# A change to a kernel

A Trainium2 kernel in raw Bass. Each change is traced through the code before it is run; then its result is given, and at the end why.

## The inputs

From the reference program:

~~~python
D_MODEL = 1024
BATCH = 1
SEQ = 512
DEPTH = 2
CHUNK = 64
N_A_LAYERS = DEPTH // 2
N_B_LAYERS = DEPTH - N_A_LAYERS
A_HEADS = 8
A_DQK = D_MODEL // 16
A_DV = D_MODEL // 8
A_QK = A_HEADS * A_DQK
A_V = A_HEADS * A_DV
A_IN = 2 * A_QK + 2 * A_V + 2 * A_HEADS
B_HEADS = 16
B_DH = D_MODEL // B_HEADS
B_DIM = B_HEADS * B_DH
LEFT_CHUNKS = 8
BAND = (LEFT_CHUNKS + 1) * CHUNK
MAX_REL = 256
N_REL = 2 * MAX_REL + 1
D_FF = -(-8 * D_MODEL // (3 * 256)) * 256
EPS = 1e-6
NEG_INIT = -1e30
DEPTH_2 = 1
HEAD_DIM = 64
DA_HEADS = 4
DA_QK = DA_HEADS * 2 * HEAD_DIM
DA_V = DA_HEADS * 2 * HEAD_DIM
NA_HEADS = 8
NA_W = NA_HEADS * HEAD_DIM
GRID_W = 64
NA_ROWS = 8
NA_COLS = 16
Q_BLOCK = 128
D_FF_2 = int(math.ceil(8 * D_MODEL / 3 / 256) * 256)
IN_COLS = 2 * DA_QK + DA_V + 3 * NA_W + 2 * D_MODEL
NEG = -1e30
_drawn_inputs = setup_inputs
def setup_inputs(seed=0):
    out = dict(first_inputs(seed))
    for name, value in second_inputs(seed + 1).items():
        if name != "x":
            out[name + "_2"] = value
    return out
def setup_inputs(seed=0):
    import zlib
    import numpy as np
    out = dict(_drawn_inputs(seed))
    spreads = {}
    factors = {'b_rel_bias': 3.807,
     'kv_norm_g': 3.245,
     'lambda_q1_2': 8.0,
     'subln_w_2': 3.631,
     'rpb_2': 4.007,
     'post_mix_w_2': 3.373,
     'pre_ffn_w_2': 3.435,
     'post_ffn_w_2': 4.84}
    for name, (base, spread) in spreads.items():
        noise = np.random.default_rng([zlib.crc32(name.encode()), seed]).standard_normal(out[name].shape)
        drawn = base * np.exp(spread * noise) if base else spread * noise
        out[name] = __import__('jax').numpy.asarray(drawn.astype(out[name].dtype))
    for name, factor in factors.items():
        out[name] = (out[name] * factor).astype(out[name].dtype)
    return out
~~~

## The kernel

This version passes the check below. Parts that the changes do not touch are left out, as marked.

~~~python
import math
from contextlib import ExitStack
import concourse.bass as bass
from concourse import mybir
F32 = mybir.dt.float32
F32R = mybir.dt.float32r
ACT = mybir.ActivationFunctionType
ALU = mybir.AluOpType
P = 128
S = 512
D = 1024
DT = D // P
TT = S // P
# ... lines 14 to 16 left out
B_HEADS, DH = 16, 64
# ... lines 18 to 22 left out
NA_HEADS, NA_ROWS, NA_COLS, GRID_W = 8, 8, 16, 64
NEG = -1e30
LN_EXP = "natural_log_exp_and_others"
LAMBDA_INIT = 0.8 - 0.6 * math.exp(0.0)
SCALE = DH ** -0.5
UP = 1.0 / SCALE
SLOT = 8 * 256
(MIX0, FFN0, KVN, MIX1, FFN1, FINAL, PREMIX, POSTMIX, PREFFN, POSTFFN) = (8 * i for i in range(10))
GHEAD, BGATE2, SUBLN, NGAIN = 80, 88, 104, 105
# ... lines 32 to 38 left out
def plan():
    st = {}
    def add(name, kind, blocks, kt=DT, squares=False):
        st[name] = Stage(name, kind, blocks, kt)
        st[name].squares = squares
# ... lines 44 to 104 left out
        last = self.first + len(self.blocks)
# ... lines 106 to 118 left out
def build(nc, x, a_w_in, a_b_gate, a_g_head, a_w_out, b_w_q, b_rel_bias, b_w_o, kv_norm_g, w_kv,
# ... lines 120 to 122 left out
    st = plan()
# ... lines 124 to 127 left out
    with ExitStack() as ctx:
        def sem(name):
            return ctx.enter_context(nc.semaphore(name))
        def sb(name, shape, dt=F32):
            return ctx.enter_context(nc.sbuf_tensor(name, shape, dt))
        ident = sb("ident", [P, P])
        ones = sb("ones", [P, P])
        gains = sb("gains", [P, NGAIN + DT])
        ss = sb("ss", [P, S])
        rs = sb("rs", [P, S])
        rowmax = sb("rowmax", [P, P])
        rowsum = sb("rowsum", [P, P])
# ... lines 140 to 145 stand in the diff
        wh = sb("wh", [P, 2, SLOT], F32R)
        wl = sb("wl", [P, 2, SLOT], F32R)
        res = sb("res", [P, DT, S])
        xh = sb("xh", [P, DT, S], F32R)
        xl = sb("xl", [P, DT, S], F32R)
        KB = 1024
        region_base = nc.sbuf_base
        sb("region", [P, 104 * KB // 4])
        def at(name, kb, shape, dt=F32):
            return nc.alloc_sbuf_tensor_at(name, shape, dt, offset=region_base + int(kb * KB))
        work = at("work", 64, [P, 4, S])
# ... lines 157 to 164 left out
        xin = at("xin", 0, [P, TT, D])
# ... lines 166 to 169 left out
        gload = at("gload", 72, [P, P])
        lrow = at("lrow", 75, [1, 4, DH])
# ... lines 172 to 178 left out
        hq = at("hq", 68, [P, 2, S])
        wg = at("wg", 73, [P, DT, 16])
# ... lines 181 to 186 stand in the diff
        lf = at("lf", 80, [A_HEADS, S])
        gb = at("gb", 82, [A_HEADS, S])
# ... lines 189 to 218 left out
        psum = ctx.enter_context(nc.psum_tensor("psum", [P, 8, S], F32))
        ext_dram = nc.dram_tensor("ext_scratch", [B_HEADS, EXT], F32, kind="Internal").ap()
        rp_dram = nc.dram_tensor("rp_scratch", [NA_HEADS * 15, RPW], F32, kind="Internal").ap()
        w_loaded = [sem("w_loaded0"), sem("w_loaded1")]
        w_hi, w_lo = sem("w_hi"), sem("w_lo")
        mm_done = sem("mm_done")
        block_out = sem("block_out")
        n_hi, n_lo = sem("n_hi"), sem("n_lo")
        norm_sum = sem("norm_sum")
        norm_root, norm_rs, ss_zero = sem("norm_root"), sem("norm_rs"), sem("ss_zero")
        sq_src, tile_sq, ss_added = sem("sq_src"), sem("tile_sq"), sem("ss_added")
        tile_sq2, ss2_added, fin_step, fin_root, fin_res = (
            sem(n) for n in ("tile_sq2", "ss2_added", "fin_step", "fin_root", "fin_res"))
# ... lines 232 to 238 stand in the diff
        rpt_in, rpt_ready = [sem("rpt_in0"), sem("rpt_in1")], sem("rpt_ready")
        const = sem("const")
        gain_t, gain_out, gain_ready = sem("gain_t"), sem("gain_out"), sem("gain_ready")
        xt_done, xt_out = sem("xt_done"), sem("xt_out")
        wg_hi, wg_lo, g_done, g_step, g_act = sem("wg_hi"), sem("wg_lo"), sem("g_done"), sem("g_step"), sem("g_act")
        gf_in, u_t, u_ready = sem("gf_in"), sem("u_t"), sem("u_ready")
        lam_step, lam_exp, lam_mm = sem("lam_step"), sem("lam_exp"), sem("lam_mm")
        o_step, o_ready = sem("o_step"), sem("o_ready")
        a_gn, a_floor, a_gm, a_s, a_d, a_mask, a_p = (
            sem(n) for n in ("a_gn", "a_floor", "a_gm", "a_s", "a_d", "a_mask", "a_p"))
        a_den, a_abs, a_max, a_lnd, a_r, a_hs, a_sq, a_ss, a_ln, a_t, a_f, a_y, a_hi, a_lo = (
            sem(n) for n in ("a_den", "a_abs", "a_max", "a_lnd", "a_r", "a_hs", "a_sq", "a_ss", "a_ln", "a_t", "a_f",
                             "a_y", "a_hi", "a_lo"))
        s_done, s_biased, s_exp, s_inv, s_prob = (sem(n) for n in ("s_done", "s_biased", "s_exp", "s_inv", "s_prob"))
        t_done, t_out, pv_done, y_hi, y_lo = (sem(n) for n in ("t_done", "t_out", "pv_done", "y_hi", "y_lo"))
        d_sq, d_ss, d_ln, d_rs, d_full, absd_ready, absd_scaled = (
# ... lines 255 to 261 stand in the diff
        b_stream = Stream(st, ["B_v0", "B_k1", "B_q1", "B_v1", "B_k2", "B_q2", "B_v2", "B_k3", "B_q3", "B_v3",
                               "B_outA"], B_RATE)
# ... lines 264 to 276 left out
        def _(sp):
# ... lines 278 to 340 left out
            def load_one(s, name, i):
                load(s, name, (i // 2) if s.blocks > 1 else 0, (s.b0 + i) % 2)
# ... lines 343 to 352 left out
            def load_c_stream():
# ... lines 354 to 356 left out
                for s, i in c_stream.blocks:
# ... lines 358 to 360 left out
                    load_one(s, s.name, i)
            def load_stage(name):
                s = st[name]
                if s.blocks == 1:
                    load_one(s, name, 0)
                    return
                with nc.sync.Fori(0, s.blocks // 2) as j:
# ... lines 368 to 394 stand in the diff
                elif name == "B_v0":
                    load_b_stream()
# ... lines 397 to 401 left out
            for t in range(TT):
                sp.wait_ge(ot_out, 2 * (t + 1))
                sp.dma_start(out_t[:, t, :], result[:, t, :]).then_inc(stored, 16)
            sp.wait_ge(stored, 16 * TT)
# ... lines 406 to 457 left out
        def _(act):
            def split(pair, b, par, n, merges=0):
                act.wait_ge(w_loaded[par], (pair + 1) * 32 + merges * 16)
                if not isinstance(b, int) or b >= 2:
                    act.wait_ge(mm_done, b - 1)
                nc.scalar.copy(wh[:, par, 0:n], stage[:, par, 0:n]).then_inc(w_hi, 1)
            def part_hi(which, t, src):
                n, hi, lo, gain = SPLIT[which]
                nc.scalar.activation(hi[:, bass.ds(t, 1), :], src, ACT.Identity,
                                     scale=gains[:, bass.ds(t + gain, 1)]).then_inc(n_hi, 1)
            def outputs(name, b, i, par):
                two = st[name].kind != "down"
                act.wait_ge(block_out, b + 1)
                for a in range(2 if two else 1):
# ... lines 472 to 478 stand in the diff
                        part_hi(name, t, tile)
                    if name == "down01":
                        nc.scalar.activation(x2h[:, bass.ds(t, 1), :], tile, ACT.Identity,
                                             scale=gains[:, bass.ds(t + MIX1, 1)]).then_inc(q_hi, 1)
                    nc.scalar.activation(work[:, buf:buf + 1, :], tile, ACT.Square).then_inc(tile_sq, 1)
                    if name == "down21":
                        nc.scalar.activation(post[:, bass.ds(t, 1), :], tile, ACT.Identity,
                                             scale=gains[:, bass.ds(t + POSTFFN, 1)]).then_inc(post_ready, 1)
                    if name == "down11":
                        nc.scalar.activation(work[:, 2 + par:3 + par, :], tile, ACT.Square,
                                             scale=gains[:, bass.ds(t + FINAL, 1)]).then_inc(tile_sq2, 1)
# ... lines 490 to 499 left out
            def merge_epilogue(j, par):
                act.wait_ge(m_in, j + 1)
                nc.scalar.activation(work[:, 2 * par, :], work[:, 2 * par, :], ACT.Sigmoid,
                                     bias=gains[:, bass.ds(j + BGATE2 + DT, 1)]).then_inc(m_sig, 1)
                nc.scalar.activation(za[:, bass.ds(j, 1), :], za[:, bass.ds(j, 1), :], ACT.Sigmoid,
                                     bias=gains[:, bass.ds(j + BGATE2, 1)]).then_inc(m_sig, 1)
# ... lines 506 to 536 left out
            def gate_logarithm(b):
# ... lines 538 to 543 left out
                act.wait_ge(o_step, 3 * c + 1)
                nc.scalar.activation(otmp[:, :, :], otmp[:, :, :], ACT.Exp, scale=-1.0).then_inc(o_step, 1)
                act.wait_ge(o_step, 3 * c + 2)
# ... lines 547 to 557 stand in the diff
                act.wait_ge(g_step, 3)
                nc.scalar.activation(lf[:, :], lf[:, :], ACT.Exp, scale=-1.0).then_inc(g_act, 1)
                act.wait_ge(g_act, 2)
                nc.scalar.activation(lf[:, :], lf[:, :], ACT.Ln, bias=1.0).then_inc(g_act, 1)
                split_of(3)
                act.wait_ge(g_step, 9)
                nc.scalar.copy(gmx[:, :], gm[:, :]).then_inc(g_act, 1)
                nc.scalar.copy(gnx[:, :], gn[:, :]).then_inc(g_act, 1)
                act.wait_ge(u_t, 1)
                nc.scalar.copy(ut[:, :, :], psum[:, 6, 0:TT * A_HEADS].rearrange("p (t h) -> p t h", t=TT)
# ... lines 568 to 571 left out
                for s in range(len(A_RATE)):
# ... lines 573 to 592 left out
                    if j == 1 and p < A_PAIRS:
                        if p >= 1:
                            act.wait_ge(a_den, 2 * p)
                        for t in range(TT):
                            for a in range(2):
                                e = 2 * p + a
                                act.wait_ge(a_gm, e + 1)
                                nc.scalar.activation(pt[:, a, t, 0:S - t * P], psum[:, 6 + a, t * P:S], ACT.Exp,
                                                     bias=ut[:, t, e:e + 1], scale=-1.0).then_inc(a_d, 1)
# ... lines 602 to 621 left out
            def attention_b():
# ... lines 623 to 630 left out
                for s in range(B_STEPS + 2):
                    if s < B_STEPS:
                        n = (s % TT + 1) * P
                        for a in range(2):
                            g = 2 * s + a
                            row = work[:, g % 4, 0:n]
                            act.wait_ge(s_biased, g + 1)
                            nc.scalar.activation(row, row, ACT.Exp, bias=rowmax[:, g:g + 1], scale=-1.0,
                                                 accum_out=rowsum[:, g:g + 1]).then_inc(s_exp, 1)
                    u = s - 1
                    if 0 <= u < B_STEPS:
# ... lines 642 to 645 left out
                        for a in range(2):
                            act.wait_ge(t_done, 2 * u + a + 1)
                            nc.scalar.copy(pt[:, a, 0:n, qt * P:(qt + 1) * P],
                                           psum[:, 6, 0:n * P].rearrange("p (k q) -> p k q", q=P)).then_inc(t_out, 1)
                    if s % TT == 1 and s > TT:
                        p = s // TT - 1
                        act.wait_ge(pv_done, p + 1)
                        nc.scalar.copy(yh[:, p, :], psum[:, 7, :]).then_inc(y_hi, 1)
                    for b in b_stream.splits(s):
# ... lines 655 to 661 stand in the diff
                    root((1, 3, 6)[f])
                    nc.scalar.preload_act_table(ACT.Sigmoid)
                linear(f"up{f}0", norm)
                linear(f"down{f}0")
                if f == 2:
                    for i in range(2 * TT):
                        t, a = divmod(i, 2)
                        act.wait_ge(rt_done, i + 1)
                        nc.scalar.copy(result[:, t, 512 * a:512 * a + 512], psum[:, 4 + i % 2, :]).then_inc(rt_out, 1)
                linear(f"up{f}1")
# ... lines 672 to 678 stand in the diff
                split_of(first + 1)
                root(4)
                act.wait_ge(fin_step, 2)
                nc.scalar.activation(work[:, 0, :], work[:, 0, :], ACT.Sqrt, bias=eps[:, 0:1]).then_inc(fin_root, 1)
                split_of(first + 2)
                split_of(first + 3)
                rows_of_rs(2)
# ... lines 686 to 688 left out
                for s in range(C_STEPS + 2):
                    if s < C_STEPS:
                        for a in range(2):
                            g = C_SCORE0 + 2 * s + a
                            row = work[:, g % 4, :]
                            act.wait_ge(s_biased, g + 1)
                            nc.scalar.activation(row, row, ACT.Exp, bias=rowmax[:, g:g + 1], scale=-1.0,
                                                 accum_out=rowsum[:, g:g + 1]).then_inc(s_exp, 1)
# ... lines 697 to 707 left out
                    if 0 <= u < C_STEPS:
# ... lines 709 to 711 left out
                        for a in range(1 if u < DA_STEPS else 2):
                            act.wait_ge(t_done, c_turns(u) + a + 1)
                            nc.scalar.copy(pt[:, a, :, qt * P:(qt + 1) * P],
                                           psum[:, 6, :].rearrange("p (k q) -> p k q", q=P)).then_inc(t_out, 1)
                    if part == 1 and head >= 0:
                        act.wait_ge(pv_done, C_HEAD0 + head + 1)
                        if head < DA_HEADS:
                            nc.scalar.activation(ss[:, :], psum[:, 7, :], ACT.Square).then_inc(d_sq, 1)
                        else:
                            nc.scalar.copy(ybh[:, head - DA_HEADS, :], psum[:, 7, :]).then_inc(y_hi, 1)
                    for b in c_stream.splits(s):
# ... lines 723 to 750 stand in the diff
            feed_forward(1)
            attention_c()
            nc.scalar.preload_act_table(ACT.Sqrt)
            linear("C_out")
            root(5)
            for t in range(DT):
                act.wait_ge(sq_src, t + 1)
                part_hi("post_mix", t, res[:, t:t + 1, :])
            for t in range(DT):
# ... lines 760 to 766 stand in the diff
        def _(dve):
            vec = nc.vector
            def split(b, par, n):
                dve.wait_ge(w_hi, b + 1)
                vec.tensor_tensor(wl[:, par, 0:n], stage[:, par, 0:n], wh[:, par, 0:n].bitcast(F32),
                                  ALU.subtract).then_inc(w_lo, 1)
            def add_square(event, t, buf):
                dve.wait_ge(tile_sq, t + 8 * event + 1)
                dve.wait_ge(ss_zero, event + 1)
                if not isinstance(t, int) or 8 * event + t:
                    dve.wait_ge(ss_added, t + 8 * event)
                vec.tensor_tensor(ss[:, :], ss[:, :], work[:, buf, :], ALU.add).then_inc(ss_added, 1)
            def part_lo(which, t, src):
                n, hi, lo, gain = SPLIT[which]
                dve.wait_ge(n_hi, t + DT * n + 1)
                vec.scalar_tensor_tensor(out=lo[:, bass.ds(t, 1), :], in0=src, scalar=gains[:, bass.ds(t + gain, 1)],
                                         in1=hi[:, bass.ds(t, 1), :].bitcast(F32),
                                         op0=ALU.mult, op1=ALU.subtract).then_inc(n_lo, 1)
# ... lines 785 to 902 left out
            def split_of(b):
                split(b, b % 2, weights_of(blocks[b]))
# ... lines 905 to 907 left out
            def gate_finish(b):
                c = int(blocks[b].name[3])
                z = og[:, 2 * c:2 * c + 2, :]
                dve.wait_ge(o_step, 3 * c + 3)
                vec.scalar_tensor_tensor(out=z, in0=z, scalar=0.0, in1=otmp[:, :, :],
# ... lines 913 to 924 stand in the diff
                vec.tensor_scalar(gf[:, :], gf[:, :], 0.0, None, ALU.min).then_inc(g_step, 1)
                split_of(2)
                dve.wait_ge(g_act, 3)
                dve.wait_ge(g_step, 4)
                vec.tensor_tensor(lf[:, :], gf[:, :], lf[:, :], ALU.subtract).then_inc(g_step, 1)
                dve.wait_ge(g_step, 5)
                vec.tensor_tensor_scan(gb[:, :], ones[0:A_HEADS, 0:1].to_broadcast([A_HEADS, S]), lf[:, :], 0.0,
                                       ALU.mult, ALU.add).then_inc(g_step, 1)
                dve.wait_ge(g_step, 6)
                vec.tensor_tensor(gu[:, :], gi[0:A_HEADS, :], gb[:, :], ALU.subtract).then_inc(g_step, 1)
                dve.wait_ge(g_step, 7)
                dve.wait_ge(const, 15)
                vec.tensor_tensor_scan(gm[0:A_HEADS, :], gu[:, :], gu[:, :], NEG, ALU.max, ALU.max).then_inc(g_step, 1)
                dve.wait_ge(g_step, 8)
                vec.scalar_tensor_tensor(out=gn[0:A_HEADS, :], in0=gb[:, :], scalar=-1.0, in1=gm[0:A_HEADS, :],
# ... lines 940 to 945 stand in the diff
                dve.wait_ge(g_act, 5)
                vec.tensor_tensor(gnx[32:32 + A_HEADS, :], gn[0:A_HEADS, :], gnx[0:A_HEADS, :].bitcast(F32),
                                  ALU.subtract).then_inc(g_step, 1)
                epilogue_of(2)
                for s in range(len(A_RATE) + 1):
# ... lines 951 to 961 left out
                    def probabilities(t):
                        for a in range(2):
# ... lines 964 to 967 left out
                            row = pt[:, a, t, 0:n]
# ... lines 969 to 1004 left out
            def attention_b():
# ... lines 1006 to 1011 left out
                for s in range(B_STEPS + 3):
# ... lines 1013 to 1034 left out
                    if s < B_STEPS:
                        g = 2 * s
                        dve.wait_ge(s_exp, g + 2)
                        vec.reciprocal(rowinv[:, g:g + 2], rowsum[:, g:g + 2]).then_inc(s_inv, 1)
                        dve.wait_ge(s_inv, s + 1)
                        for a in range(2):
                            row = work[:, (g + a) % 4, 0:n]
# ... lines 1042 to 1052 stand in the diff
                linear(f"up{f}1")
                if f == 1:
                    vec.memset(ss2[:, :], 0.0).then_inc(ss2_added, 1)
                linear(f"down{f}1")
            def both_norms(between):
                norm_scale(4)
                w = work[:, 0, :]
                vec.tensor_tensor(w, psum[:, 5, :], rs[:, :], ALU.mult).then_inc(fin_step, 1)
                dve.wait_ge(fin_step, 1)
                vec.tensor_tensor(w, w, rs[:, :], ALU.mult).then_inc(fin_step, 1)
# ... lines 1063 to 1073 left out
            def attention_c():
# ... lines 1075 to 1085 left out
                for s in range(C_STEPS + 3):
                    n, qt = divmod(s, TT)
                    head = n - 1
                    if s < C_STEPS:
# ... lines 1090 to 1093 left out
                        for a in range(2):
                            g = C_SCORE0 + 2 * s + a
                            row, scores = work[:, g % 4, :], psum[:, 4 + a, :]
                            if s < DA_STEPS:
                                bias = absd[:, 384 - qt * P:384 - qt * P + S]
                                turned = c_turns(s - 1)
                            else:
                                bias = rpt[:, n % 2, a, 6 - 2 * qt:14 - 2 * qt, ::-1]
                                row = row.rearrange("p (a b) -> p a b", b=GRID_W)
# ... lines 1103 to 1151 left out
            vec.tensor_scalar(gains[:, 0:GHEAD], gains[:, 0:GHEAD], math.sqrt(D), None, ALU.mult).then_inc(gain_ready, 1)
            vec.tensor_scalar(gains[:, GHEAD:BGATE2], gains[:, GHEAD:BGATE2], math.sqrt(A_DV), None,
                              ALU.mult).then_inc(gain_ready, 1)
            vec.tensor_scalar(gains[:, SUBLN:NGAIN], gains[:, SUBLN:NGAIN], (1.0 - LAMBDA_INIT) * math.sqrt(2 * DH),
                              None, ALU.mult).then_inc(gain_ready, 1)
# ... lines 1157 to 1171 stand in the diff
            dve.wait_ge(tab_step, 1)
            vec.tensor_copy(ext[:, N_REL - first:EXT],
                            ext[:, N_REL - first - 1:N_REL - first].to_broadcast([B_HEADS, EXT - N_REL + first])
# ... lines 1175 to 1186 stand in the diff
            feed_forward(1)
            attention_c()
            linear("C_out")
            norm_scale(5)
            dve.wait_ge(fin_res, DT)
            for t in range(DT + 1):
                if t >= 1:
                    dve.wait_ge(post_scaled, t)
                    vec.tensor_tensor(res[:, t - 1, :], res[:, t - 1, :], mixed[:, t - 1, :], ALU.add).then_inc(sq_src, 1)
                if t < DT:
                    vec.scalar_tensor_tensor(out=mixed[:, t, :], in0=mixed[:, t, :],
                                             scalar=gains[:, POSTMIX + t:POSTMIX + t + 1],
                                             in1=rs[:, :], op0=ALU.mult, op1=ALU.mult).then_inc(post_scaled, 1)
# ... lines 1200 to 1208 stand in the diff
                t, a = divmod(i, 2)
                dve.wait_ge(ot_done, i + 1)
                r = result[:, t, 512 * a:512 * a + 512]
                vec.scalar_tensor_tensor(out=r, in0=psum[:, (5 + i) % 8, :], scalar=rst[:, t, 0:1], in1=r,
                                         op0=ALU.mult, op1=ALU.add).then_inc(ot_out, 1)
        @block.tensor
        def _(pe):
            mm = nc.tensor.matmul
            def three(out, a_hi, a_lo, b_hi, b_lo, start, stop):
                mm(out, a_hi, b_lo, start=start, stop=False)
                mm(out, a_lo, b_hi, start=False, stop=False)
                return mm(out, a_hi, b_hi, start=False, stop=stop)
# ... lines 1221 to 1240 left out
            def multiply(name, b, par, first):
                s = st[name]
                pe.wait_ge(w_lo, b + 1)
                if not isinstance(b, int) or b >= 2:
                    pe.wait_ge(block_out, b - 1)
                if first:
                    sem_, count = ready(name)
                inh, inl = inputs(name)
                kt = s.kt
                whp, wlp = wh[:, par], wl[:, par]
                if s.kind == "tokens":
                    for t in range(TT):
                        o = psum[:, 2 * par + t // 2, 256 * (t % 2):256 * (t % 2) + 256]
                        for k in range(kt):
                            if first and t == 0:
                                pe.wait_ge(sem_, count + k + 1)
                            last = three(o, inh[:, k, t * P:(t + 1) * P], inl[:, k, t * P:(t + 1) * P],
                                         whp[:, k * 256:(k + 1) * 256], wlp[:, k * 256:(k + 1) * 256],
                                         k == 0, k == kt - 1)
                elif s.kind == "down":
                    for k in range(kt):
                        if first:
                            pe.wait_ge(sem_, count + k + 1)
                        last = three(psum[:, 2 * par, :], whp[:, k * P:(k + 1) * P], wlp[:, k * P:(k + 1) * P],
                                     inh[:, k, :], inl[:, k, :], k == 0, k == kt - 1)
                else:
                    order = [(a, k) for k in range(kt) for a in range(2)] if first else [
                        (a, k) for a in range(2) for k in range(kt)]
                    for a, k in order:
                        if first and a == 0:
                            pe.wait_ge(sem_, count + k + 1)
                        c = (a * DT + k) * P if s.kind == "up" else k * 256 + a * P
                        last = three(psum[:, 2 * par + a, :], whp[:, c:c + P], wlp[:, c:c + P],
                                     inh[:, k, :], inl[:, k, :], k == 0, k == kt - 1)
                last.then_inc(mm_done, 1)
            def unit(s, i, u):
# ... lines 1277 to 1290 left out
                else:
# ... lines 1292 to 1295 left out
                    last = three(psum[:, 2 * par + a, :], whp[:, c:c + P], wlp[:, c:c + P],
                                 inh[:, k, :], inl[:, k, :], k == 0, k == s.kt - 1)
                if u == s.units - 1:
                    last.then_inc(mm_done, 1)
            def units_of(stream, step, i, of):
# ... lines 1301 to 1313 stand in the diff
                last.then_inc(u_t, 1)
                for s in range(len(A_RATE)):
                    p, j = divmod(s, A_PHASES)
                    def scores(t):
                        g, n = 8 * p + 2 * t, S - t * P
                        c = 2 * P if t == 3 else 0
                        for a in range(2):
                            rows = slice(A_DQK * a, A_DQK * a + A_DQK)
                            mm(psum[:, 4 + a, c:c + n], qk[rows, 4 + p, t * P:(t + 1) * P], qk[rows, p, t * P:S],
# ... lines 1323 to 1412 left out
            def attention_c():
# ... lines 1414 to 1420 left out
                for s in range(C_STEPS + 2):
# ... lines 1422 to 1453 left out
                    for a in range(2):
                        if 0 <= u < C_STEPS and (a == 0 or u >= DA_STEPS):
# ... lines 1456 to 1460 left out
                            row = work[:, (C_SCORE0 + 2 * u + a) % 4, :]
# ... lines 1462 to 1484 left out
            def linear(name, norm=None):
                s = st[name]
                multiply(name, s.b0, 0, True)
                if norm is not None:
                    norm_total(norm)
                multiply(name, s.b0 + 1, 1, False)
                if s.blocks == 4:
                    multiply(name, s.b0 + 2, 0, False)
                    multiply(name, s.b0 + 3, 1, False)
                elif s.blocks > 4:
                    with nc.tensor.Fori(1, s.blocks // 2) as j:
# ... lines 1496 to 1502 stand in the diff
                mm(psum[:, 4, :], ones[:, :], ss[:, :], start=True, stop=True).then_inc(norm_sum, 1)
            def turn(tensor, i, bank):
                t, a = divmod(i, 2)
                for k in range(4):
                    last = nc.tensor.transpose(psum[:, bank, k * P:(k + 1) * P],
                                               tensor[:, 4 * a + k, t * P:(t + 1) * P], ident[:, :])
                return last
            def feed_forward(f):
                linear(f"up{f}0", (1, 3, 6)[f])
                linear(f"down{f}0")
                if f == 2:
                    for i in range(2 * TT):
                        if i >= 2:
                            pe.wait_ge(rt_out, i - 1)
                        turn(res, i, 4 + i % 2).then_inc(rt_done, 1)
                linear(f"up{f}1")
                linear(f"down{f}1")
            def turn_rs(n):
# ... lines 1521 to 1551 stand in the diff
            feed_forward(1)
            attention_c()
# ... lines 1554 to 1567 stand in the diff
        "b_gate_2", "lambda_q1_2", "lambda_k1_2", "lambda_q2_2", "lambda_k2_2", "subln_w_2", "rpb_2",
        "w_branch_a_2", "w_branch_b_2", "w_out_2", "post_mix_w_2", "pre_ffn_w_2", "w_gate_2", "w_up_2", "w_down_2",
# ... lines 1570 to 1584 left out
~~~

## The check

Each version is built for the chip and then run in the instruction-level simulator with its race detector on. The run must end, and the outputs must be finite and agree with the reference within bounds. A version can fail by a data race, a semaphore race, a deadlock, NaN or inf, wrong values, a read of memory that it has not written, or a refusal by the build. The simulator fills memory that was never written with NaN and refuses most reads of bytes that still belong to an earlier tile.

## Change 1, to the kernel above

~~~diff
--- before.py
+++ after.py
@@ -140,6 +140,7 @@
         rowinv = sb("rowinv", [P, P])
         lam = sb("lam", [P, 8])
         rst = sb("rst", [P, TT, 8])
+        xsq = sb("xsq", [P, TT])
         namask = sb("namask", [P, GRID_W])
         eps = sb("eps", [P, 2])
         stage = sb("stage", [P, 2, SLOT])
@@ -181,6 +182,9 @@
         wgh = at("wgh", 73.5, [P, DT, 16], F32R)
         wgl = at("wgl", 74, [P, DT, 16], F32R)
         brow = at("brow", 74.5, [16, 1])
+        xjunk = at("xjunk", 64, [P, 2, D])
+        dg2 = at("dg2", 80, [P, D])
+        dg = at("dg", 68, [P, TT, P])
         ut = at("ut", 74.75, [P, TT, A_HEADS])
         gi = at("gi", 76, [16, S])
         gf = at("gf", 78, [A_HEADS, S])
@@ -232,7 +236,10 @@
         rst_t, rst_ready, h_in = sem("rst_t"), sem("rst_ready"), sem("h_in")
         h_sig, h_act, h_full, h_hi, h_lo = sem("h_sig"), sem("h_act"), sem("h_full"), sem("h_hi"), sem("h_lo")
         m_in, m_sig, m_a, m_sum, m_hi, m_lo = (sem(n) for n in ("m_in", "m_sig", "m_a", "m_sum", "m_hi", "m_lo"))
-        x_in, small_in, gate_in = sem("x_in"), sem("small_in"), sem("gate_in")
+        x_in = [sem(f"x_in{t}") for t in range(TT)]
+        gain_in, small_in, gate_in = sem("gain_in"), sem("small_in"), sem("gate_in")
+        q0_in, q0_hi, q0_lo = sem("q0_in"), sem("q0_hi"), sem("q0_lo")
+        x_sq, x_sq3, x_root, x_diag, x_rs = sem("x_sq"), sem("x_sq3"), sem("x_root"), sem("x_diag"), sem("x_rs")
         tab_in, tab_step, tab_out = sem("tab_in"), sem("tab_step"), sem("tab_out")
         relb_in, relb_ready = [sem("relb_in0"), sem("relb_in1")], sem("relb_ready")
         q_hi, q_lo = sem("q_hi"), sem("q_lo")
@@ -255,7 +262,7 @@
             sem(n) for n in ("d_sq", "d_ss", "d_ln", "d_rs", "d_full", "absd_ready", "absd_scaled"))
         post_scaled, rt_done, rt_out, post_ready, tok_rs, ot_done, ot_out, stored = (
             sem(n) for n in ("post_scaled", "rt_done", "rt_out", "post_ready", "tok_rs", "ot_done", "ot_out", "stored"))
-        EVENT = {"x": 0, "A_outB": 1, "down01": 2, "B_outB": 3, "down11": 4, "C_out": 5, "post_mix": 6, "down21": 7}
+        EVENT = {"A_outB": 0, "down01": 1, "B_outB": 2, "down11": 3, "C_out": 4, "post_mix": 5, "down21": 6}
         SPLIT = {"x": (0, xh, xl, MIX0), "A_outB": (1, x2h, x2l, FFN0), "down01": (2, xh, xl, KVN),
                  "B_outB": (3, x2h, x2l, FFN1), "down11": (4, xh, xl, FINPRE), "post_mix": (5, xh, xl, PREFFN)}
         a_stream = Stream(st, a_names, A_RATE)
@@ -368,27 +375,22 @@
                     load(s, name, j, 0)
                     load(s, name, j, 1)
             for t in range(TT):
-                sp.dma_start(xin[:, t, :], x[0, t * P:(t + 1) * P, :]).then_inc(x_in, 16)
-            vectors = [(MIX0, norm_mix_g[0]), (FFN0, norm_ffn_g[0]), (KVN, kv_norm_g), (MIX1, norm_mix_g[1]),
-                       (FFN1, norm_ffn_g[1]), (FINAL, final_norm_g), (PREMIX, pre_mix_w[0]),
-                       (POSTMIX, post_mix_w[0]), (PREFFN, pre_ffn_w[0]), (POSTFFN, post_ffn_w[0]),
-                       (GHEAD, a_g_head[0]), (BGATE2, b_gate[0]), (SUBLN, subln_w[0])]
-            for row, v in vectors:
-                n = v.shape[0] // P
-                sp.dma_start(gload[row:row + n, :], v.rearrange("(a b) -> a b", b=P)).then_inc(small_in, 16)
+                sp.dma_start(xin[:, t, :], x[0, t * P:(t + 1) * P, :]).then_inc(x_in[t], 16)
+            for k, n, signal in ((0, 4, q0_in), (4, 2, w_loaded[0]), (6, 2, w_loaded[0])):
+                sp.dma_start(stage[:, 0, k * 256:(k + n) * 256].rearrange("p (k n) -> p k n", k=n),
+                             a_w_in[0][k * P:(k + n) * P, 0:256].rearrange("(k p) n -> p k n", p=P)).then_inc(signal, 16)
+            load_one(st["A_k0"], "A_k0", 0)
             sp.dma_start(brow[:, :], a_b_gate[0].rearrange("(a b) -> a b", b=1)).then_inc(small_in, 16)
             for i, v in enumerate((lambda_q1, lambda_k1, lambda_q2, lambda_k2)):
                 sp.dma_start(lrow[0:1, i, :], v).then_inc(small_in, 16)
-            sp.dma_start(wg[:, :, :], a_w_in[0, :, 3072:3088].rearrange("(k p) n -> p k n", p=P)).then_inc(gate_in, 16)
             sp.dma_start(extsrc[:, :], b_rel_bias[0]).then_inc(tab_in, 16)
             sp.dma_start(rpsrc[:, :], rpb[0].rearrange("h a b -> (h a) b")).then_inc(tab_in, 16)
-            load_one(st["A_q0"], "A_q0", 0)
-            load_one(st["A_k0"], "A_k0", 0)
+            load_one(st["A_v0"], "A_v0", 0)
             sp.wait_ge(tab_step, 3)
             sp.dma_start(ext_dram, ext[:, :]).then_inc(tab_out, 16)
             sp.dma_start(rp_dram, rppad[:, :]).then_inc(tab_out, 16)
             sp.wait_ge(tab_out, 32)
-            for name in list(st)[2:]:
+            for name in list(st)[3:]:
                 if name == "A_o0":
                     for s, i in a_stream.blocks:
                         load_one(s, s.name, i)
@@ -472,7 +474,9 @@
                     t = 2 * i + a if two else i
                     buf = 2 * par + a if two else par
                     tile = {"C_out": mixed, "down21": acc}.get(name, res)[:, bass.ds(t, 1), :]
-                    act.wait_ge(ss_added, t + 8 * EVENT[name] - (3 if two else 1))
+                    used = t + 8 * EVENT[name] - (3 if two else 1)
+                    if not isinstance(used, int) or used > 0:
+                        act.wait_ge(ss_added, used)
                     if name == "down11" and (not isinstance(t, int) or t >= 2):
                         act.wait_ge(ss2_added, t - 1)
                     if name in SPLIT:
@@ -547,11 +551,11 @@
                 nc.scalar.activation(otmp[:, :, :], otmp[:, :, :], ACT.Ln, bias=1.0).then_inc(o_step, 1)
             def attention_a():
                 split_of(1)
-                root(0)
+                act.wait_ge(lam_step, 2)
+                nc.scalar.activation(lam[0:1, 2:4], lam[0:1, 0:2], ACT.Exp).then_inc(lam_exp, 1)
                 act.wait_ge(g_step, 2)
                 act.dma_start(gf[:, :], gi[A_HEADS:2 * A_HEADS, :]).then_inc(gf_in, 16)
                 split_of(2)
-                rows_of_rs(0)
                 nc.scalar.preload_act_table_set(LN_EXP)
                 act.wait_ge(const, 9)
                 nc.scalar.copy(selr[:, :, :], sel[:, :, :]).then_inc(g_act, 1)
@@ -655,7 +659,7 @@
                         split_of(b)
                 linear("B_outB")
             def root(k):
-                act.wait_ge(norm_sum, k + 1)
+                act.wait_ge(norm_sum, k)
                 nc.scalar.activation(rs[:, :], psum[:, 4, :], ACT.Sqrt, bias=eps[:, 0:1]).then_inc(norm_root, 1)
             def feed_forward(f):
                 def norm():
@@ -672,7 +676,7 @@
                 nc.scalar.preload_act_table(ACT.Sqrt)
                 linear(f"down{f}1")
             def rows_of_rs(n):
-                act.wait_ge(rst_t, n + 1)
+                act.wait_ge(rst_t, n)
                 nc.scalar.copy(rst[:, :, :], psum[:, 6, 0:TT * 8].rearrange("p (t h) -> p t h", t=TT)).then_inc(rst_ready, 1)
             def attention_c():
                 first = st["C_qa0"].b0
@@ -723,28 +727,49 @@
                         split_of(b)
                 nc.scalar.preload_act_table(ACT.Sigmoid)
                 linear("C_merge")
-            for t in range(2):
+            vectors = [(MIX0, norm_mix_g[0]), (FFN0, norm_ffn_g[0]), (KVN, kv_norm_g), (MIX1, norm_mix_g[1]),
+                       (FFN1, norm_ffn_g[1]), (FINAL, final_norm_g), (PREMIX, pre_mix_w[0]),
+                       (POSTMIX, post_mix_w[0]), (PREFFN, pre_ffn_w[0]), (POSTFFN, post_ffn_w[0]),
+                       (GHEAD, a_g_head[0]), (BGATE2, b_gate[0]), (SUBLN, subln_w[0])]
+            for row, v in vectors:
+                n = v.shape[0] // P
+                act.dma_start(gload[row:row + n, :], v.rearrange("(a b) -> a b", b=P)).then_inc(gain_in, 16)
+            act.dma_start(wg[:, :, :], a_w_in[0, :, 3072:3088].rearrange("(k p) n -> p k n", p=P)).then_inc(gate_in, 16)
+            def squares_of(t):
+                act.wait_ge(x_in[t], 16)
+                if t == 2:
+                    act.wait_ge(x_sq, 1)
+                nc.scalar.activation(xjunk[:, t % 2, :], xin[:, t, :], ACT.Square, accum_out=xsq[:, t:t + 1]).then_inc(x_sq, 1)
+            def tile_hi(t):
                 act.wait_ge(xt_done, t + 1)
-                nc.scalar.copy(res[:, t, :], psum[:, 4 + t, :]).then_inc(xt_out, 1)
+                part_hi("x", t, psum[:, 2 + t % 5:3 + t % 5, :])
+            def tile_copy(t):
+                nc.scalar.copy(res[:, t, :], psum[:, 2 + t % 5, :]).then_inc(xt_out, 1)
+            squares_of(0)
+            squares_of(1)
             act.wait_ge(gain_t, 1)
             nc.scalar.copy(gains[:, 0:NGAIN], psum[:, 7, 0:NGAIN]).then_inc(gain_out, 1)
+            squares_of(2)
+            act.wait_ge(gain_ready, 3)
+            tile_hi(0)
+            act.wait_ge(q0_in, 16)
+            nc.scalar.copy(wh[:, 0, 0:SLOT // 2], stage[:, 0, 0:SLOT // 2]).then_inc(q0_hi, 1)
+            tile_hi(1)
+            tile_copy(0)
             act.wait_ge(gate_in, 16)
             nc.scalar.copy(wgh[:, :, :], wg[:, :, :]).then_inc(wg_hi, 1)
-            act.wait_ge(lam_step, 2)
-            nc.scalar.activation(lam[0:1, 2:4], lam[0:1, 0:2], ACT.Exp).then_inc(lam_exp, 1)
-            for t in range(DT):
-                if t >= 2:
-                    act.wait_ge(xt_done, t + 1)
-                    nc.scalar.copy(res[:, t, :], psum[:, 4 + t % 2, :]).then_inc(xt_out, 1)
-                act.wait_ge(xt_out, t + 1)
-                if t == 0:
-                    act.wait_ge(gain_ready, 3)
-                part_hi("x", t, res[:, t:t + 1, :])
-                if t >= 4:
-                    act.wait_ge(ss_added, t - 3)
-                nc.scalar.activation(work[:, t % 4, :], res[:, t, :], ACT.Square).then_inc(tile_sq, 1)
-            split(0, 0, 0, SLOT)
+            tile_copy(1)
+            tile_hi(2)
+            act.wait_ge(w_loaded[0], 32)
+            nc.scalar.copy(wh[:, 0, SLOT // 2:SLOT], stage[:, 0, SLOT // 2:SLOT]).then_inc(w_hi, 1)
+            tile_copy(2)
+            for t in range(3, DT):
+                tile_hi(t)
+                tile_copy(t)
             act.wait_ge(const, 6)
+            act.wait_ge(x_sq, 3)
+            act.wait_ge(x_sq3, 1)
+            nc.scalar.activation(rst[:, :, 0:1], xsq[:, :].unsqueeze(2), ACT.Sqrt, bias=eps[:, 0:1]).then_inc(x_root, 1)
             attention_a()
             feed_forward(0)
             attention_b()
@@ -760,7 +785,7 @@
                 act.wait_ge(ss_added, 8 * EVENT["post_mix"] + t - 3)
                 nc.scalar.activation(work[:, t % 4, :], res[:, t, :], ACT.Square).then_inc(tile_sq, 1)
             feed_forward(2)
-            act.wait_ge(norm_sum, 8)
+            act.wait_ge(norm_sum, 7)
             nc.scalar.activation(rst[:, :, :], psum[:, 4, 0:TT * 8].rearrange("p (t h) -> p t h", t=TT), ACT.Sqrt,
                                  bias=eps[:, 0:1]).then_inc(norm_root, 1)
         @block.vector
@@ -913,12 +938,23 @@
                                          op0=ALU.min, op1=ALU.subtract).then_inc(o_ready, 1)
             def attention_a():
                 split_of(1)
-                norm_scale(0)
+                dve.wait_ge(x_rs, 1)
+                vec.tensor_copy(rs[:, :], psum[:, 4, :]).then_inc(x_rs, 1)
+                dve.wait_ge(small_in, 16 * 5)
+                for i in range(2):
+                    vec.tensor_tensor_reduce(lrow[0:1, 2 * i, :], lrow[0:1, 2 * i, :], lrow[0:1, 2 * i + 1, :], 1.0, 0.0,
+                                             ALU.mult, ALU.add, lam[0:1, i:i + 1]).then_inc(lam_step, 1)
+                dve.wait_ge(x_rs, 2)
                 dve.wait_ge(g_done, 1)
                 vec.tensor_tensor(gi[:, :], psum[0:16, 7, :], rs[0:16, :], ALU.mult).then_inc(g_step, 1)
                 dve.wait_ge(g_step, 1)
+                dve.wait_ge(small_in, 16 * 5)
                 vec.tensor_scalar(gi[:, :], gi[:, :], brow[:, 0:1], None, ALU.add).then_inc(g_step, 1)
                 epilogue_of(0)
+                dve.wait_ge(lam_exp, 1)
+                vec.tensor_tensor(lam[0:1, 4:5], lam[0:1, 3:4], lam[0:1, 2:3], ALU.subtract).then_inc(lam_step, 1)
+                dve.wait_ge(lam_step, 3)
+                vec.tensor_scalar(lam[0:1, 4:5], lam[0:1, 4:5], -LAMBDA_INIT, None, ALU.add).then_inc(lam_step, 1)
                 dve.wait_ge(gf_in, 16)
                 vec.scalar_tensor_tensor(out=lf[:, :], in0=gf[:, :], scalar=-1.0, in1=gf[:, :],
                                          op0=ALU.mult, op1=ALU.max).then_inc(g_step, 1)
@@ -940,6 +976,8 @@
                                          op0=ALU.mult, op1=ALU.subtract).then_inc(g_step, 1)
                 epilogue_of(1)
                 split_of(3)
+                dve.wait_ge(lam_mm, 1)
+                vec.tensor_copy(lam[:, 5:6], psum[:, 5, 0:1]).then_inc(lam_step, 1)
                 dve.wait_ge(g_act, 4)
                 vec.tensor_tensor(gmx[32:32 + A_HEADS, :], gm[0:A_HEADS, :], gmx[0:A_HEADS, :].bitcast(F32),
                                   ALU.subtract).then_inc(g_step, 1)
@@ -1042,11 +1080,11 @@
                             vec.tensor_scalar(row, row, rowinv[:, g + a:g + a + 1], None, ALU.mult).then_inc(s_prob, 1)
                 linear("B_outB")
             def norm_scale(k):
-                dve.wait_ge(norm_root, k + 1)
+                dve.wait_ge(norm_root, k)
                 vec.reciprocal(rs[:, :], rs[:, :]).then_inc(norm_rs, 1)
                 if k != 4:
                     vec.memset(ss[:, :], 0.0).then_inc(ss_zero, 1)
-                dve.wait_ge(norm_rs, k + 1)
+                dve.wait_ge(norm_rs, k)
             def feed_forward(f):
                 linear(f"up{f}0", lambda: norm_scale((1, 3, 6)[f]))
                 linear(f"down{f}0")
@@ -1157,15 +1195,29 @@
             dve.wait_ge(gain_ready, 3)
             vec.tensor_tensor(gains[:, FINPRE:FINPRE + DT], gains[:, FINAL:FINAL + DT], gains[:, PREMIX:PREMIX + DT],
                               ALU.mult).then_inc(gain_ready, 1)
+            dve.wait_ge(x_in[3], 16)
+            vec.tensor_tensor_reduce(dg2[:, :], xin[:, 3, :], xin[:, 3, :], 1.0, 0.0, ALU.mult, ALU.add,
+                                     xsq[:, 3:4]).then_inc(x_sq3, 1)
+            def tile_lo(t):
+                part_lo("x", t, psum[:, 2 + t % 5:3 + t % 5, :])
+            tile_lo(0)
+            dve.wait_ge(q0_hi, 1)
+            vec.tensor_tensor(wl[:, 0, 0:SLOT // 2], stage[:, 0, 0:SLOT // 2], wh[:, 0, 0:SLOT // 2].bitcast(F32),
+                              ALU.subtract).then_inc(q0_lo, 1)
+            tile_lo(1)
             dve.wait_ge(wg_hi, 1)
             vec.tensor_tensor(wgl[:, :, :], wg[:, :, :], wgh[:, :, :].bitcast(F32), ALU.subtract).then_inc(wg_lo, 1)
-            for i in range(2):
-                vec.tensor_tensor_reduce(lrow[0:1, 2 * i, :], lrow[0:1, 2 * i, :], lrow[0:1, 2 * i + 1, :], 1.0, 0.0,
-                                         ALU.mult, ALU.add, lam[0:1, i:i + 1]).then_inc(lam_step, 1)
-            dve.wait_ge(lam_exp, 1)
-            vec.tensor_tensor(lam[0:1, 4:5], lam[0:1, 3:4], lam[0:1, 2:3], ALU.subtract).then_inc(lam_step, 1)
-            dve.wait_ge(lam_step, 3)
-            vec.tensor_scalar(lam[0:1, 4:5], lam[0:1, 4:5], -LAMBDA_INIT, None, ALU.add).then_inc(lam_step, 1)
+            tile_lo(2)
+            dve.wait_ge(w_hi, 1)
+            vec.tensor_tensor(wl[:, 0, SLOT // 2:SLOT], stage[:, 0, SLOT // 2:SLOT],
+                              wh[:, 0, SLOT // 2:SLOT].bitcast(F32), ALU.subtract).then_inc(w_lo, 1)
+            for t in range(3, DT):
+                tile_lo(t)
+            dve.wait_ge(x_root, 1)
+            vec.reciprocal(rst[:, :, 0:1], rst[:, :, 0:1]).then_inc(rst_ready, 1)
+            dve.wait_ge(rst_ready, 1)
+            vec.tensor_tensor(dg[:, :, :], ident[:, :].unsqueeze(1).to_broadcast([P, TT, P]),
+                              rst[:, :, 0:1].to_broadcast([P, TT, P]), ALU.mult).then_inc(x_diag, 1)
             dve.wait_ge(tab_in, 32)
             first = MAX_REL - (P - 1)
             vec.tensor_scalar(ext[:, 0:N_REL - first], extsrc[:, first:N_REL], UP, None, ALU.mult).then_inc(tab_step, 1)
@@ -1175,12 +1227,6 @@
                             ).then_inc(tab_step, 1)
             dve.wait_ge(const, 6)
             vec.tensor_scalar(rppad[:, 48:79], rpsrc[:, ::-1], UP, None, ALU.mult).then_inc(tab_step, 1)
-            for t in range(DT):
-                part_lo("x", t, res[:, t:t + 1, :])
-                add_square(0, t, t % 4)
-            dve.wait_ge(lam_mm, 1)
-            vec.tensor_copy(lam[:, 5:6], psum[:, 6, 0:1]).then_inc(lam_step, 1)
-            split(0, 0, SLOT)
             attention_a()
             feed_forward(0)
             attention_b()
@@ -1200,9 +1246,9 @@
                 if t >= 1:
                     part_lo("post_mix", t - 1, res[:, t - 1:t, :])
             for t in range(DT):
-                add_square(6, t, t % 4)
+                add_square(5, t, t % 4)
             feed_forward(2)
-            dve.wait_ge(norm_root, 8)
+            dve.wait_ge(norm_root, 7)
             vec.reciprocal(rst[:, :, :], rst[:, :, :]).then_inc(tok_rs, 1)
             dve.wait_ge(tok_rs, 1)
             for i in range(2 * TT):
@@ -1301,13 +1347,34 @@
                 for s, j, u in stream.part(step, i, of):
                     unit(s, j, u)
             def attention_a():
-                multiply("A_q0", 0, 0, True)
-                norm_total(0)
+                for k in range(DT):
+                    if k >= 1 and k + 5 < DT:
+                        tile_turn(k + 5)
+                    pe.wait_ge(n_lo, k + 1)
+                    if k == 0:
+                        pe.wait_ge(q0_lo, 1)
+                        pe.wait_ge(wg_lo, 1)
+                    if k == DT // 2:
+                        pe.wait_ge(w_lo, 1)
+                    for a in range(2):
+                        c = k * 256 + a * P
+                        last = three(psum[:, a, :], wh[:, 0, c:c + P], wl[:, 0, c:c + P], xh[:, k, :], xl[:, k, :],
+                                     k == 0, k == DT - 1)
+                    if k == DT - 1:
+                        last.then_inc(mm_done, 1)
+                    last = three(psum[0:16, 7, :], wgh[:, k, :], wgl[:, k, :], xh[:, k, :], xl[:, k, :],
+                                 k == 0, k == DT - 1)
+                last.then_inc(g_done, 1)
+                pe.wait_ge(x_diag, 1)
+                pe.wait_ge(xt_out, DT)
+                for t in range(TT):
+                    last = mm(psum[:, 4, t * P:(t + 1) * P], ones[:, :], dg[:, t, :], start=True, stop=True)
+                last.then_inc(x_rs, 1)
                 multiply("A_k0", 1, 1, False)
-                turn_rs(0)
+                pe.wait_ge(lam_step, 4)
+                mm(psum[:, 5, 0:1], ones[0:1, :], lam[0:1, 4:5], start=True, stop=True).then_inc(lam_mm, 1)
                 multiply("A_v0", 2, 0, False)
                 pe.wait_ge(g_step, 7)
-                pe.wait_ge(rst_ready, 1)
                 for t in range(TT):
                     last = nc.tensor.transpose(psum[:, 6, t * A_HEADS:(t + 1) * A_HEADS], gu[:, t * P:(t + 1) * P],
                                                ident[0:A_HEADS, 0:A_HEADS])
@@ -1496,7 +1563,7 @@
                         multiply(name, s.b0 + 2 * j, 0, False)
                         multiply(name, s.b0 + 2 * j + 1, 1, False)
             def norm_total(k):
-                pe.wait_ge(ss_added, 8 * (k + 1))
+                pe.wait_ge(ss_added, 8 * k)
                 if k == 4:
                     pe.wait_ge(ss2_added, DT + 1)
                     mm(psum[:, 5, :], ones[:, :], ss2[:, :], start=True, stop=True)
@@ -1521,31 +1588,30 @@
                 if n == 2:
                     pe.wait_ge(fin_step, 5)
                 else:
-                    pe.wait_ge(norm_rs, (1, 3)[n])
+                    pe.wait_ge(norm_rs, 2)
                 for t in range(TT):
                     last = nc.tensor.transpose(psum[:, 6, t * 8:(t + 1) * 8], rs[0:8, t * P:(t + 1) * P], ident[0:8, 0:8])
                 last.then_inc(rst_t, 1)
-            pe.wait_ge(const, 8)
-            pe.wait_ge(x_in, 16 * TT)
-            for k in range(DT):
-                if k == 2:
-                    pe.wait_ge(small_in, 16 * 18)
+            def tile_turn(k):
+                pe.wait_ge(n_lo, k - 4)
+                pe.wait_ge(xt_out, k - 4)
+                for t in range(TT):
+                    last = nc.tensor.transpose(psum[:, 2 + k % 5, t * P:(t + 1) * P], xin[:, t, k * P:(k + 1) * P],
+                                               ident[:, :])
+                last.then_inc(xt_done, 1)
+            pe.wait_ge(const, 7)
+            for t in range(TT):
+                pe.wait_ge(x_in[t], 16)
+                if t == TT - 1:
+                    pe.wait_ge(gain_in, 16 * 13)
                     nc.tensor.transpose(psum[:, 7, 0:NGAIN], gload[0:NGAIN, :],
                                         ident[0:NGAIN, 0:NGAIN]).then_inc(gain_t, 1)
-                if k >= 2:
-                    pe.wait_ge(xt_out, k - 1)
-                for t in range(TT):
-                    last = nc.tensor.transpose(psum[:, 4 + k % 2, t * P:(t + 1) * P], xin[:, t, k * P:(k + 1) * P],
+                for k in range(5):
+                    last = nc.tensor.transpose(psum[:, 2 + k, t * P:(t + 1) * P], xin[:, t, k * P:(k + 1) * P],
                                                ident[:, :])
-                last.then_inc(xt_done, 1)
-            pe.wait_ge(lam_step, 4)
-            mm(psum[:, 6, 0:1], ones[0:1, :], lam[0:1, 4:5], start=True, stop=True).then_inc(lam_mm, 1)
-            pe.wait_ge(wg_lo, 1)
-            for k in range(DT):
-                pe.wait_ge(n_lo, k + 1)
-                last = three(psum[0:16, 7, :], wgh[:, k, :], wgl[:, k, :], xh[:, k, :], xl[:, k, :],
-                             k == 0, k == DT - 1)
-            last.then_inc(g_done, 1)
+                    if t == TT - 1:
+                        last.then_inc(xt_done, 1)
+            tile_turn(5)
             attention_a()
             feed_forward(0)
             attention_b()
@@ -1554,14 +1620,14 @@
             linear("C_out")
             norm_total(5)
             feed_forward(2)
-            pe.wait_ge(ss_added, 8 * 8)
+            pe.wait_ge(ss_added, 8 * 7)
             for t in range(TT):
                 last = mm(psum[:, 4, t * 8:(t + 1) * 8], ss[:, t * P:(t + 1) * P], ones[:, 0:8], start=True, stop=True)
             last.then_inc(norm_sum, 1)
             pe.wait_ge(post_ready, DT)
             for i in range(2 * TT):
                 if i == 2 * TT - 1:
-                    pe.wait_ge(norm_root, 8)
+                    pe.wait_ge(norm_root, 7)
                 turn(post, i, (5 + i) % 8).then_inc(ot_done, 1)
 _INS = ["x", "a_w_in", "a_b_gate", "a_g_head", "a_w_out", "b_w_q", "b_rel_bias", "b_w_o", "kv_norm_g", "w_kv",
         "norm_mix_g", "norm_ffn_g", "ffn_w_gate", "ffn_w_up", "ffn_w_down", "final_norm_g", "pre_mix_w_2", "w_in_2",
~~~

### Trace

1. The diff in order.
   - SBUF: `xsq` (16 bytes per partition). In the region: `xjunk` at 64 to 72 KB, `dg2` at 80 to 84, `dg` at 68 to 70.
   - Semaphores: `x_in` per tile, `gain_in`, three `q0_*`, five `x_*`. `EVENT` loses "x" and every number drops by one.
   - SP: A_q0 loaded in three pieces, A_v0 loaded early, vectors and `wg` moved to ACT's queue, the stage list starts at 3.
   - ACT: guarded `ss_added` wait; `root`, `rows_of_rs` and the final `norm_sum` counts shifted; new startup.
   - DVE: row sums, tile splits, `dg`, `lam` work moved, shifted `norm_scale`.
   - PE: const 8 becomes 7, transposes through banks 2 to 6, fused A_q0 and gate loop, `x_rs` in bank 4, `lam` in bank 5.

2. SBUF total in bytes: `ident` and `ones` 1024, `gains` 452, `ss` and `rs` 4096, three row arrays 1536, `lam` 32, `rst` 128, `namask` 256, `eps` 8, `stage`/`wh`/`wl` 49152, `res`/`xh`/`xl` 49152, region 106496. That is 212332, and 212348 with `xsq`. The Trainium skill (SBUF) leaves about 208 KiB, 212992 bytes. Alignment of `xsq` costs at most a few tens of bytes, so the sum fits.

3. Region overlaps. `xjunk` covers the bytes of `work`, which the old startup already wrote at this point. `squares_of(2)` reuses slot 0 after `x_sq` 1. `dg` lies over slot 1: DVE writes it after `x_root`, and ACT issues that root only after `act.wait_ge(x_sq, 3)`. `dg2` shares bytes with `lf` and `gb`. Its completion raises `x_sq3`, ACT waits for it, and DVE waits for `x_root` before anything that leads to `lf`. The table buffers' offsets are left out.

4. A_q0 load. Pieces k=0..3 raise `q0_in` to 16; k=4..5 and k=6..7 raise `w_loaded[0]` to 32. ACT waits for each full total, and `split` for block 2 asks (1+1)*32 = 64, so the count stays aligned. The halves have 1024 elements, SLOT//2. PE indexes `c = k * 256 + a * P`, the formula of `multiply`. Columns 0:256 cannot be checked against the block definition, which is left out, but they are the start of q. If the load's hidden guard waits for `w_lo` 1 before A_v0, DVE reaches that before its own `tab_in` wait, so no cycle forms.

5. Transposes by bank: tiles 0..4 go to 2..6, then 5, 6, 7 go to 2, 3, 4. `tile_turn(5)` waits `n_lo` 1 and `xt_out` 1; k=1 turns tile 6 (waits 2), k=2 turns tile 7 (waits 3). Each is exactly the release of the bank's old tile by both readers. ACT reaches `tile_copy(0)` after `tile_hi(1)`, which needs only `xt_done` 2, already issued. `tile_copy(2)` follows `w_hi`, which needs only DMA. No deadlock.

6. Could ACT and DVE meet in one bank? `tile_lo(t)` reads bank 2+t%5 after `n_hi`, while `tile_copy(t)` may read the same bank, with nothing between them. For t=3 they start nearly together. Both are reads, so no value is raced. The Trainium skill (PSUM) states that ScalarE-read with VectorE-read in one bank and quadrant does collide on the chip. This is a genuine silicon hazard. The check is a simulator with a race detector; whether it counts two reads as a bank conflict is not settled by the printed lines. This stays open as the chief risk.

7. Bank 7: `gload` is transposed, ACT copies it and raises `gain_out`, DVE scales, and then `n_lo` rises. PE's gate matmuls start after `n_lo` 1, hence after that copy. The groups in banks 0, 1 and 7 interleave but occupy different banks, so each `start` clears only its own bits.

8. Norm of x. ACT sums tiles 0..2, DVE tile 3; `xsq` is complete at `x_sq` 3 and `x_sq3` 1. Sqrt goes to `rst[:, :, 0:1]`, DVE inverts it, waits `rst_ready` 1 and builds diagonals. `ones` times `dg[:, t, :]` gives every partition rst of token n in column n, the old `rs`. Bank 4 last held tile 7: PE waits `xt_out` 8 and has waited `n_lo` 8. DVE copies after `x_rs` 1 and waits `x_rs` 2 before using `rs`. Only column 0 of `rst` is fresh; the visible consumer form is `rst[:, t, 0:1]`.

9. Shifted counts. First A_outB square: event 0, `ss_zero` 1 from the startup clear; `norm_scale(1)` gives 2 for event 1. `norm_total(1)` waits `ss_added` 8. `root(1)` waits `norm_sum` 1 and `norm_scale(1)` waits `norm_root` 1. Last: six norms, then the final at 7 with `ss_added` 56. `rows_of_rs(1)` waits `rst_t` 1 and `rows_of_rs(2)` waits 2, while `turn_rs(1)` waits `norm_rs` 2, raised by `norm_scale(2)`. In `outputs`, t=0..3 give `used` of -3..0 and are skipped; t=4 waits for 1, the release of buffer 0. All agree.

10. `lam`. DMAs on `small_in` total 5*16 = 80. DVE does the two reductions before `epilogue_of(0)`; ACT's Exp waits `lam_step` 2. PE waits `lam_step` 4 only after A_k0 is issued, and DVE reaches 4 after the epilogue of block 0, whose `mm_done` was already issued. No cycle. Bank 5 last held tile 3, released by `xt_out` 8 and `n_lo` 8.

11. Is bank 5 rewritten by scores before `vec.tensor_copy(lam[:, 5:6], psum[:, 5, 0:1])`? That copy precedes the `gmx` and `gnx` low parts on DVE. The bank 6 and 7 gate-row products that `a_gm` announces need those parts. Whether scores follow them in the first step is in omitted lines; the visible phases, with ACT reading gate rows at j=1, suggest so. No failure can be drawn from it.

12. Remaining PE waits. The dropped `rst_ready` wait protected bank 6 against ACT's old `rst` copy, which is gone. The transposes of `gu` reuse tile 4's bank, released by step 8's waits. Const 8 to 7: the gpsimd order is left out; PE's first needs are `ident`, then `ones` much later. `xin` is fully read before A_q0's `mm_done`, and the squares precede `x_root`, so later reuse of its bytes is safe.

13. Operands: `scalar_tensor_tensor` takes one PSUM input and one SBUF input, no DMA touches PSUM, and the fp32 outputs fit one bank each.

14. Weighing. No certain fault was found. The riskiest new access is the reuse of banks 2 to 4 by tiles 5 to 7, closed by `pe.wait_ge(n_lo, k - 4)` with `pe.wait_ge(xt_out, k - 4)`. What remains possible is the read-read bank meeting of step 6, then the hidden order of step 11 and the const count. The forecast is a pass, with a conflict report (B) as the main alternative.

Verdict before the run: it passes the check (chance of passing: 70 in 100).

### Result

The version failed with a data race.

~~~text
PsumBankConflict: PSUM bank conflict (core 0): DVE READ(psum) and the earlier Activation READ(psum) both use PSUM bank 2, partitions 0-31, and nothing orders them: the earlier instruction is Activation instruction #22 and engine DVE is only synchronized with Activation instructions through #19.
Prior Instruction I-1063 : ACT TensorCopy out=[dt.float32@res_set:[[4096, 128], [1, 512]]] in=[dt.float32@psum_set+1024:[[4096, 128], [1, 512]]]  update:S[xt_out]++1
Current Instruction I-3321 : DVE TensorScalarPtr wait:S[n_hi]>=1 out=[dt.float32r@xl_set:[[4096, 128], [1, 512]]] in=[dt.float32@psum_set+1024:[[4096, 128], [1, 512]], dt.float32@gains_set:[[113, 128], [1, 1]], dt.float32@xh_set:[[4096, 128], [1, 512]]] op0=AluOpType.mult reverse0=False op1=AluOpType.subtract reverse1=False apply_transpose=False is_tensor_scalar_addr=False is_scalar_tensor_tensor=True is_tensor_tensor_scan=False negate_second_output=False  update:S[n_lo]++1
~~~

## Trying a fix

Step 6 found this: I-3321 is `tile_lo(0)`, waiting only `n_hi` 1, and I-1063 is `tile_copy(0)`, both reading bank 2. The repair needs one PSUM reader at a time; reading `res` after `xt_out` covers all eight tiles without holding ACT for `n_lo`.

~~~diff
--- before.py
+++ after.py
@@ -1200,5 +1200,6 @@
                                      xsq[:, 3:4]).then_inc(x_sq3, 1)
             def tile_lo(t):
-                part_lo("x", t, psum[:, 2 + t % 5:3 + t % 5, :])
+                dve.wait_ge(xt_out, t + 1)
+                part_lo("x", t, res[:, t:t + 1, :])
             tile_lo(0)
             dve.wait_ge(q0_hi, 1)
~~~

Only ACT now reads the transposed tiles from PSUM, and `res` holds the same fp32 values. `tile_copy(t)` waits on nothing that `tile_lo(t)` or a later DVE instruction supplies, except older tiles' `n_lo` through `tile_turn`, so no cycle appears. What remains is what the early stop hid: bank 5 between the `lam` copy and the first scores, the const count, and region offsets. A pass is more likely than not. Chance of passing: 77 in 100.

The patched version passed the check.

The run bears out that moving DVE's read to `res`, behind the wait on `xt_out`, removes the conflict; the patched version was not run on a chip. The patch cures the fault: ACT alone reads the transposed tiles from PSUM. It gives up DVE's direct read, so each `tile_lo(t)` follows `tile_copy(t)`, while ACT keeps its own direct read in `tile_hi`. The bank 5 order, the const count and the region offsets that the forecast names rest in part on left-out lines, and the check reported nothing there.

## Why change 1 failed

The Trainium skill (PSUM) decides the case: two engines may not access one bank and quadrant at once, reads against reads included. Before the change ACT's copy into `res` was the only read of a transposed tile, and both parts took `res` behind it. On a chip, overlapping ScalarE and VectorE reads of one bank and quadrant raise `PSUM_COLLISION` and mostly return wrong data.

The trace in hindsight. Step 6 reached the fault and did not follow it through. It wrote "Both are reads, so no value is raced" and left open whether the check counts two reads as a bank conflict. The page that it cites includes reads against reads and says that colliding reads mostly get wrong data, so the first sentence is false on a chip wherever the two overlap.

The step also picked t=3 because the instructions start nearly together. Closeness does not matter to an ordering check. At t=0 `part_lo` waits for `n_hi` 1, while `tile_copy(0)` comes after `tile_hi(1)` and signals only `xt_out`, which DVE did not wait for. That already shows a missing order on every schedule.

Step 14's "No certain fault was found" falls with this, and so does its choice of the reuse of banks 2 to 4 as the riskiest new access, since the pair of step 6 was the unordered one. Step 5 checked that PE waits for both readers before it reuses a bank, not that the readers wait for each other. In the patched version DVE no longer reads those banks, so the `n_lo` wait in `tile_turn` is no longer needed for that reuse. Step 2's sum and step 9's shifted counts recount correctly.

To carry over. When a change lets two of TensorE, ScalarE and VectorE access one PSUM bank and quadrant, look for an order, by a wait or a chain of waits, between each access of the one and each access of the other, reads included. A wait by TensorE for both readers before it reuses the bank does not order them against each other.
